# A change to a kernel

A Trainium2 kernel in Tile. Each change is traced through the code before it is run; then its result is given, and at the end why.

## The inputs

From the reference program:

~~~python
D_MODEL = 1024
BATCH = 1
SEQ = 512
DEPTH = 1
D_CONV = D_MODEL
CONV_K = 3
HEAD_DIM = 64
N_HEADS = D_MODEL // HEAD_DIM
N_KV_HEADS = 4
GROUP = N_HEADS // N_KV_HEADS
D_ATTN = N_HEADS * HEAD_DIM
D_KV = N_KV_HEADS * HEAD_DIM
WINDOW = 128
BLOCK = 128
ROPE_THETA = 10000.0
D_FF = 2816
N_MOD = 9
EPS = 1e-6
ADA_INIT = 0.5
NEG_INF = -1e30
IN_SPLITS = [D_CONV, D_CONV, D_CONV, D_ATTN, D_KV, D_KV, D_MODEL, D_MODEL]
IN_OFFSETS = [int(o) for o in np.cumsum(IN_SPLITS)[:-1]]
D_IN = int(sum(IN_SPLITS))
MEM_LEN = 256
MIX_WIDTH = D_MODEL
HGRN_WIDTH = MIX_WIDTH // 2
MLSTM_WIDTH = MIX_WIDTH - HGRN_WIDTH
HGRN_HEADS = 4
HGRN_HEAD_DIM = HGRN_WIDTH // HGRN_HEADS
MLSTM_HEADS = 4
MLSTM_HEAD_DIM = MLSTM_WIDTH // MLSTM_HEADS
CONV_WIDTH = 5
XATTN_HEADS = 4
XATTN_HEAD_DIM = D_MODEL // XATTN_HEADS
D_FF_2 = 4 * D_MODEL
CHUNK = 64
NORM_EPS = 1e-6
MLSTM_FGATE_BIAS = 3.0
D_IN_2 = 5 * HGRN_WIDTH + 4 * MLSTM_WIDTH + 4 * MLSTM_HEADS
_drawn_inputs = setup_inputs
def setup_inputs(seed=0):
    out = dict(first_inputs(seed))
    for name, value in second_inputs(seed + 1).items():
        if name != "x":
            out[name + "_2"] = value
    return out
def setup_inputs(seed=0):
    import zlib
    import numpy as np
    out = dict(_drawn_inputs(seed))
    spreads = {}
    factors = {'g_ffn1': 5.853,
     'sinks': 8.0,
     'g_ffn2': 6.203,
     'norm_xattn_2': 8.0,
     'norm_mem_2': 7.83,
     'hgrn_norm_2': 2.776,
     'mlstm_conv_b_2': 8.0,
     'mlstm_norm_2': 3.161,
     'norm_mlp_2': 6.451}
    for name, (base, spread) in spreads.items():
        noise = np.random.default_rng([zlib.crc32(name.encode()), seed]).standard_normal(out[name].shape)
        drawn = base * np.exp(spread * noise) if base else spread * noise
        out[name] = __import__('jax').numpy.asarray(drawn.astype(out[name].dtype))
    for name, factor in factors.items():
        out[name] = (out[name] * factor).astype(out[name].dtype)
    return out
~~~

## The kernel

This version passes the check below. Parts that the changes do not touch are left out, as marked.

~~~python
from contextlib import ExitStack, contextmanager, nullcontext
import numpy as np
import concourse.bacc as bacc
import concourse.bass as bass
import concourse.tile as tile
from concourse import mybir
from concourse.bass_utils import run_bass_kernel_spmd
F32 = mybir.dt.float32
F32R = mybir.dt.float32r
I32 = mybir.dt.int32
U8 = mybir.dt.uint8
AF = mybir.ActivationFunctionType
ALU = mybir.AluOpType
AX = mybir.AxisListType
S = 512
D = 1024
KT = 8
NB = 4
# ... lines 19 to 25 stand in the diff
N_AHEAD = 1
LATE = 4
SHIFT = {}
LATER = {"mix1": (34, 0), "ffn2": (36, 0), "mix2": (34, 0), "xat": (19, 51), "mlp": (22, 15), None: (14, 0)}
N_HALF = {"mix1": 5, "ffn2": 5, "mix2": 2, "xat": 2, "mlp": 2}
FIRST = {
    "mix1": [("w_in", 0, 8, 4096, 128), ("w_in", 0, 8, 4224, 128), ("w_in", 0, 4, 4352, 256)],
    "ffn2": [("w2_gu", 0, 8, 0, 128), ("w2_gu", 0, 8, 2816, 128), ("w2_gu", 0, 8, 128, 128)],
    "mix2": [("w_in_2", 0, 2, 3840, 272), ("w_in_2", 256, 2, 3840, 272), ("w_in_2", 512, 2, 3840, 272)],
    "xat": [("w_xq_2", 0, 8, 0, 128), ("w_xq_2", 0, 8, 128, 128), ("w_xq_2", 0, 8, 256, 128)],
    "mlp": [("w_up_2", 0, 8, 0, 128), ("w_up_2", 0, 8, 128, 128), ("w_up_2", 0, 8, 256, 128)],
}
NF = 3
MIX1 = (
    "q1 q0 a0 c0 u0 a1 a0 b0 a1 q2 q3 c1 a3 a2 u1 b1 a4 c2 a3 u2 a5 a4 b2 q4 a6 a5 q5 c3 a7 a6 a8 a7 a2 u3 b3 c4 "
    "u4 a9 a9 a8 ab b4 aa q6 q7 aa c5 ab u5 b5 ac c6 ad u6 b6 ae ad c7 u7 af b7 ae ac af")
MIX2 = (
    "k0 k1 t0 k4 k5 m0 m1 k2 m0 m1 k6 m1 m0 m0 k3 m0 m1 q0 m0 m1 m1 s0 m1 m0 m0 m1 k7 v0 m0 m1 m0 m1 m0 m1 m3 m2 "
    "m3 m2 v1 f0 m2 m2 m3 m3 s1 s2 m3 m3 m2 f4 m2 m2 m3 m2 m3 n0 m2 m3 m2 s3 f1 m3 m3 m2 s4 q1 f5 n0 f3 n1 n0 n1 "
    "f2 n0 n1 f6 q2 n0 n0 q3 n1 n1 o0 n0 n1 n0 n1 f7 n1 o1 n0 n0 n1 n3 n2 n0 n1 h2 o2 n2 n3 n1 o3 n2 n3 n2 n3 h0 "
    "n2 n3 n3 h3 h1 n3 n2 r0 g0 n2 n2 n2 n3 p0 g1 n3 n2 n3 p1 p2 n2 n3 g2 g3 p3")
START = (
    "c k k m N k k x 0 a M S 1 A K P a A a A a A a a A A k k K t k K w W k a A w W a A a A k a k A a k K A K a a "
    "w W F F A F F a k A A a k P F A k k P a F A F F")
W_SIZES = {
    "w_ada": (1024, 9216), "w1_gu": (1024, 5632), "w1_down": (2816, 1024),
    "w_in": (1024, 6656), "w_conv_proj": (1024, 1024), "w_attn_proj": (1024, 1024),
    "w_out": (1024, 1024), "w2_gu": (1024, 5632), "w2_down": (2816, 1024),
# ... lines 54 to 70 left out
N_ROW = 16 + 512 + 512 + 1024 + 16
class Body:
    def __init__(self, ctx, tc, w, xT, memT, cols, rows, tabs, masks, outT):
        self.tc, self.nc, self.w = tc, tc.nc, w
        self.xT, self.memT, self.cols, self.rows = xT, memT, cols, rows
# ... lines 76 to 81 left out
        self.const = pool("const", 1)
        self.actp = pool("actp", N_ACT)
        self.rawp = pool("rawp", N_RAW)
        self.whlp = pool("whlp", N_WHL)
        self.sqp = pool("sqp", 3)
        self.smallp = pool("smallp", 12)
        self.pp = pool("pp", 8 - N_PX, space=bass.MemoryType.PSUM)
        self.px = pool("px", N_PX, space=bass.MemoryType.PSUM)
        self.dram = pool("dram", 1, space=bass.MemoryType.DRAM)
        self.nhalf = 0
# ... lines 92 to 97 left out
    def T(self, dt=F32, n=512):
        return self.actp.tile([128, n], dt, tag="a", name="a")
# ... lines 100 to 102 left out
        return self.pp.tile([128, 512], F32, tag="p", name="p")
# ... lines 104 to 108 left out
    def raw(self, name, r0, nk, c0, ncol, spread=False):
        if (name, r0, c0) in self.loaded:
            return self.loaded.pop((name, r0, c0))
        out = []
        for k0, n in ((0, nk // 2), (nk // 2, nk // 2)) if spread else ((0, nk),):
            off = self.off[name]
            self.units[name].append((r0 + k0 * 128, n, c0, ncol))
            self.off[name] += 128 * n * ncol
            t = self.T() if spread else self.rawp.tile([128, 1024], F32, tag="raw", name="raw")
            t = t[:, 0:n * ncol]
            self.nc.sync.dma_start(t, self.w[name][off:off + 128 * n * ncol].rearrange("(p f) -> p f", p=128))
            out.append(t.rearrange("p (k c) -> p k c", k=n))
        return out
    def quarter(self, name, r0, c0):
        if (name, r0, c0) not in self.packed:
            self.packed[name, r0, c0] = self.off[name]
            self.units[name].append((r0, 4, c0, 256))
# ... lines 126 to 129 left out
        t = self.rawp.tile([128, 1024], F32, tag="raw", name="raw")[:, 0:1024]
        self.nc.sync.dma_start(t, self.quarter(*q))
        return t
    def add_q(self, t, *q):
        self.nc.gpsimd.dma_start(t, self.quarter(*q), accum_op=ALU.add)
    def split_q(self, src):
        t = self.whlp.tile([128, 2, 1024], F32R, tag="whl", name="whl")
# ... lines 137 to 141 left out
    def twist(self, h, full):
        nc = self.nc
        a, b = slice(0, 256), slice(256, 512)
        t1, n2, t3, t4, d = [], [], [], [], []
        def part(hi, lo, src, sl=slice(0, S)):
# ... lines 147 to 149 left out
        def step(k):
            f1, f2, w = full(k), full(k + 4), self.T()
            sl = (a, b)[k % 2]
            if k % 2 == 0:
                t4.append((self.T(F32R), self.T(F32R)))
                d.append((self.T(), self.T()))
# ... lines 156 to 160 left out
            hi, lo = part(self.T(F32R), self.T(F32R), w)
            n2.append((hi[:, a], lo[:, a]))
            t3.append((hi[:, b], lo[:, b]))
            if k % 2:
                part(*t4[k // 2], d[k // 2][1])
        def end():
            for k in range(4):
                t1.append(part(h[k][0], h[k][1], d[k // 2][0][:, (a, b)[k % 2]], b))
            q = [self.cut([t], u.start, u.stop)[0] for t in t4 for u in (a, b)]
            return self.cut(h[0:4], 0, 256), self.cut(h[4:8], 0, 256), self.cut(h[4:8], 256, 512), t1, n2, t3, q
        return step, end
    def product(self, bank, w, x, first=False):
        for i in range(2):
            for k in range(4):
                for n, (a, b) in enumerate(((0, 0), (0, 1), (1, 0))):
                    self.nc.tensor.matmul(bank[:, i * 256:i * 256 + 256], w[k][a][:, i * 128:i * 128 + 128], x[k][b],
                                          start=first and i == 0 and k == 0 and n == 0, stop=k == 3 and n == 2,
                                          skip_group_check=True)
    def unit(self, name, c1, c2, tw, evac, fills):
        nc = self.nc
        b11, b21, b22, t1, n2, t3, t4 = tw
        fills, n = list(fills), len(fills)
# ... lines 183 to 188 stand in the diff
        A, B, C, E = (self.ps() for _ in range(4))
        self.product(A, self.split_q(y), b11, True)
        self.add_q(y, name, 0, c2)
        s = self.T()
        nc.scalar.copy(s, A)
        self.product(B, self.split_q(z), b21, True)
        nc.vector.tensor_add(s, s, B)
        evac(0, 0, s)
        fill(1)
        self.product(E, w22, t4, True)
        w = self.split_q(x)
        self.add_q(x, name, 0, c1)
        self.product(C, w, t1, True)
        fill(2)
# ... lines 203 to 207 left out
        fill(3)
# ... lines 209 to 213 left out
        fill(4)
# ... lines 215 to 219 left out
    def weights(self, *q):
        return self.ready.pop(q) if q in self.ready else self.new_weights(*q)
    def new_weights(self, name, r0, nk, c0, ncol):
        t = self.whlp.tile([128, 2, 1024], F32R, tag="whl", name="whl")
        hi, lo = (t[:, i, 0:nk * ncol].rearrange("p (k c) -> p k c", k=nk) for i in range(2))
        k = 0
        for src in self.raw(name, r0, nk, c0, ncol):
            ks = slice(k, k + src.shape[1])
# ... lines 228 to 232 left out
    def mm3(self, out, lw, rx, ks=None):
        n = len(lw)
        for k in range(n) if ks is None else ks:
            for i, (a, b) in enumerate(((0, 0), (0, 1), (1, 0))):
# ... lines 237 to 240 left out
    def linear(self, name, c0, h, r0=0):
        if (name, c0) in self.begun:
            return self.begun.pop((name, c0))
        wt = self.weights(name, r0, len(h), c0, 128)
        p = self.ps()
        n = h[0][0].shape[-1]
        if self.nhalf and n == S:
            self.nhalf -= 1
            for a in range(0, S, S // 2):
                self.mm3(p[:, a:a + S // 2], wt, self.cut(h, a, a + S // 2))
        else:
            self.mm3(p[:, 0:n], wt, h)
        return p[:, 0:n]
    def lin_unit(self, name, c0, ncol, h, evac, r0=0):
        for j in range(c0, c0 + ncol, 128):
            evac(j // 128, self.linear(name, j, h, r0))
# ... lines 257 to 267 left out
        return self.tc.high_priority(offset=n) if n else nullcontext()
    def split_x(self, src):
        r, n = src.shape
        hi, lo = (self.T(F32R)[0:r, 0:n] for _ in range(2))
        with self.shift("split"):
            self.nc.scalar.copy(hi, src)
            self.nc.vector.tensor_sub(lo, src, hi.bitcast(F32))
        return hi, lo
    def res_add(self, j, p, sl, gt):
        x = self.x[j][:, sl]
        with self.shift("add"):
            if gt is None:
                return self.nc.vector.tensor_add(x, x, p)
            return self.nc.vector.scalar_tensor_tensor(x, p, gt(j), x, ALU.mult, ALU.add)
    def res_parts(self, name, r0, g, gt, c=None):
        n = 1024 // len(g)
        wt = {}
        def part(j):
# ... lines 286 to 290 left out
            return self.res_add(j, p, slice(0, S), gt)
        return [lambda j=j: part(j) for c0 in (range(0, D, n) if c is None else [c]) for j in range(c0 // 128, (c0 + n) // 128)]
# ... lines 293 to 296 left out
    def res_halves(self, name, r0, g, gt, after):
        wts = [self.weights(name, r0, 4, c0, 256) for c0 in range(0, D, 256)]
        for hf in range(2):
            sl = slice(hf * 256, hf * 256 + 256)
            p, n = {}, len(g)
            late = 0 if hf else LATE
            def part(j, ks):
                i = (j % 2) * 128
                self.mm3(p[j], self.cut(wts[j // 2], i, i + 128), self.cut(g, sl.start, sl.stop), ks)
            for j in range(late):
                p[j] = self.ps()[:, 0:256]
                part(j, range(n - 1))
            for j in range(KT):
                if j >= late:
                    p[j] = self.ps()[:, 0:256]
                part(j, range(n) if j >= late else [n - 1])
                self.res_add(j, p[j], sl, gt)
            if hf:
                for q in self.ahead[:N_AHEAD]:
                    self.ready[q] = self.new_weights(*q)
            after(hf)
        self.nhalf = self.halves
    def rsqrt(self, v, n, out=None):
# ... lines 320 to 322 left out
        nc.vector.tensor_scalar(y, t, -1.0, float(0x5F3759DF), ALU.mult, ALU.add)
        yf = y.bitcast(F32)
        for i in range(3):
            nc.vector.tensor_mul(w, yf, yf)
            nc.vector.scalar_tensor_tensor(w, w, -0.5, v, ALU.mult, ALU.mult)
            dst = yf if i < 2 or out is None else out
            nc.vector.scalar_tensor_tensor(dst, w, 1.5, yf, ALU.add, ALU.mult)
        return dst
# ... lines 331 to 344 left out
    def sq(self, tag="q"):
        return self.sqp.tile([128, 256], F32, tag=tag, name=tag)
    def mean_sq(self, x, wcol=None):
        nc = self.nc
        accs = [None, None]
        for k in range(KT):
            for i, s in enumerate([1.0] if wcol is None else [1.0, wcol(k)]):
                q = self.sq("qw"[i])
                nc.scalar.activation(q, x[k], AF.Square, scale=s)
                if 0 < k < KT - 1:
                    nc.vector.tensor_add(q, accs[i][0], q)
                if k < KT - 1:
                    accs[i] = [q]
                else:
                    accs[i].append(q)
# ... lines 360 to 368 left out
        nc.vector.tensor_scalar(v, p[:, 0:2], 1.0 / D, EPS, ALU.mult, ALU.add)
        if wcol is None:
            return v
        v2 = self.small(2)
        nc.vector.tensor_scalar(v2, p[:, 2:4], 1.0 / D, None, ALU.mult)
        return v, v2
    def bcast(self, r, pb=None):
        nc = self.nc
        dg = self.sq("t")
        nc.vector.tensor_tensor(
            dg.rearrange("p (b c) -> p b c", b=2), self.ident.unsqueeze(1).to_broadcast([128, 2, 128]),
            r.unsqueeze(2).to_broadcast([128, 2, 128]), ALU.mult)
        if pb is None:
            pb = self.psx()[:, 0:256]
        with self.at(1):
            nc.tensor.matmul(pb, self.ones, dg, start=True, stop=True)
# ... lines 385 to 391 stand in the diff
                if only is None or hf == 0:
                    rb["p"] = self.psx()
                rb[hf] = rb["p"][:, sl]
                with self.urgent(hf if only is None else None):
                    self.bcast(self.rsqrt(self.mean_sq([t[:, sl] for t in self.x]), 2), rb[hf])
                rb[2] = rb["p"]
            for k in range(KT) if only is None else [] if only == "stats" else [only]:
# ... lines 399 to 408 stand in the diff
        t = self.sq("t") if x.shape[-1] <= 256 else self.T()
        nc.vector.scalar_tensor_tensor(t, x, s, rb, ALU.mult, ALU.mult)
        hi, lo = hk[0][:, sl], hk[1][:, sl]
        if sh is None:
            nc.scalar.copy(hi, t)
            nc.vector.tensor_sub(lo, t, hi.bitcast(F32))
        else:
            nc.scalar.activation(hi, t, AF.Identity, bias=sh)
            nc.vector.scalar_tensor_tensor(lo, t, sh, hi.bitcast(F32), ALU.add, ALU.subtract)
            if whole is not None:
                nc.scalar.activation(whole[:, sl], t, AF.Identity, bias=sh)
    def norm_late(self, name, scol, stats, wide):
        nc = self.nc
        h = []
        rs = self.next_rs = self.const.tile([128, 4], F32, name=name)
        def half(hf):
            sl = slice(hf * 256, hf * 256 + 256)
            xs = [t[:, sl] for t in self.x]
            for k in range(KT):
                if hf == 0:
                    h.append((self.T(F32R), self.T(F32R)))
                hi, lo = (t[:, sl] for t in h[k])
                with self.shift(f"half{hf}"):
                    nc.scalar.activation(hi, xs[k], AF.Identity, scale=scol(k))
# ... lines 433 to 442 left out
    def norm_twice(self):
        nc = self.nc
        gg = self.const.tile([128, 8], F32, name="gg")
        nc.vector.tensor_mul(gg, self.col("g_final", 0, 8), self.col("norm_mix_2", 0, 8))
        r1 = self.const.tile([128, 4], F32, name="r1")
        def stats(xs, hf):
            m1, m2 = self.mean_sq(xs, lambda k: self.col("g_final", k))
            v = self.small(2)
            nc.vector.scalar_tensor_tensor(v, m1, EPS, m2, ALU.mult, ALU.add)
# ... lines 452 to 463 left out
        self.settle = [ready] + [lambda k=k: settle(k, k + 2) for k in range(0, KT, 2)]
        return self.norm_late("rs_mix", lambda k: gg[:, k:k + 1], stats, True)
    def spill(self, k0=0, k1=KT):
        if not hasattr(self, "x_d"):
            self.x_d = self.dram.tile([8, 128, S], F32, name="x_d")
        for k in range(k0, k1):
            self.nc.scalar.dma_start(self.x_d[k], self.x[k])
        if k1 == KT:
# ... lines 472 to 478 left out
    def unspill(self, ins):
        self.x = []
        for k in range(KT):
            t = self.T()
            self.load_after(t, self.x_d[k], ins)
            self.x.append(t)
    def setup(self):
        nc = self.nc
        self.ct = self.const.tile([128, N_COL], F32, name="ct")
        nc.sync.dma_start(self.ct, self.cols)
        self.ones = self.const.tile([128, 128], F32, name="ones")
        nc.vector.memset(self.ones, 1.0)
        self.ident = self.const.tile([128, 128], F32, name="ident")
        nc.sync.dma_start(self.ident, self.tabs[0, :, 0:128])
        self.gb = self.const.tile([128, 16], F32, name="gb")
        self.sinkt = self.const.tile([128, 16], F32, name="sinkt")
        self.mods = self.const.tile([128, 72], F32, name="mods")
        self.part = self.const.tile([128, 72], F32, name="part")
        self.sc = self.const.tile([128, 24], F32, name="scl")
# ... lines 498 to 508 stand in the diff
        nc = self.nc
        self.x = []
        for k in range(KT):
            t = self.T()
            nc.sync.dma_start(t, self.xT[k * 128:(k + 1) * 128, :])
            self.x.append(t)
    def late(self):
        nc = self.nc
        nc.sync.dma_start(self.sinkt, self.rows[:, 0:16])
        nc.sync.dma_start(self.gb, self.rows[:, 2064:2080])
        nc.vector.tensor_scalar(self.hb, self.col("b_in_2", 0, 36), 0.5, None, ALU.mult)
    def load_ada(self, m, early=False):
        if early:
# ... lines 522 to 529 stand in the diff
        self.off["w_ada"] += 128 * nk * 128
        if t is None:
            t = self.rawp.tile([128, 1024], F32, tag="raw", name="raw")
        t = t[:, 0:nk * 128]
        self.nc.sync.dma_start(t, self.w["w_ada"][off:off + 128 * nk * 128].rearrange("(p f) -> p f", p=128))
        return t
# ... lines 536 to 544 stand in the diff
            self.ada_finish(m // 8, 0, 8)
        elif 8 <= m < 16:
            self.ada_finish(1, m - 8, 1)
    def ada_finish(self, m, i, n):
        nc = self.nc
        blk, kind = divmod(m, 3)
        o = m * 8 + i
        c = self.mods[:, o:o + n]
        if kind == 1:
            g = ("g_ffn1", "g_mix", "g_ffn2")[blk]
            nc.vector.scalar_tensor_tensor(self.sc[:, blk * 8 + i:blk * 8 + i + n], c, 1.0, self.col(g, i, n),
                                           ALU.add, ALU.mult)
        elif kind == 2:
            nc.vector.tensor_scalar(c, c, 0.25 if blk != 1 else 0.5, None, ALU.mult)
    def mod_norm(self, blk, keep=False):
        return self.norm(lambda k: self.sc[:, blk * 8 + k:blk * 8 + k + 1],
                         lambda k: self.mods[:, blk * 24 + k:blk * 24 + k + 1], keep)
    def fill(self, n=1):
        for _ in range(n):
            if self.rest:
                self.rest.pop(0)()
    def load_mem(self):
        self.mem = []
        for k in range(0, KT, 2):
# ... lines 569 to 572 left out
    def mem_kv(self):
# ... lines 574 to 576 left out
        def scale():
            for k in range(0, KT, 2):
                t = self.T()
                for a in range(2):
                    nc.scalar.activation(t[:, a * 256:a * 256 + 256], m[k + a], AF.Identity,
                                         scale=self.col("norm_mem_2", k + a))
                    full.append(t[:, a * 256:a * 256 + 256])
        def split():
            for k in range(KT):
                t, g = self.T(F32R), self.col("norm_mem_2", k)
                hi, lo = t[:, 0:256], t[:, 256:512]
                nc.scalar.activation(hi, m[k], AF.Identity, scale=g)
                nc.vector.scalar_tensor_tensor(lo, m[k], g, hi.bitcast(F32), ALU.mult, ALU.subtract)
                h.append((hi, lo))
        self.kv_d = self.dram.tile([8, 128, 512], F32, name="kv_d")
        rcol = self.const.tile([128, 2], F32, name="rcol")
        self.rmem = rmem = self.const.tile([128, 256], F32, name="rmem")
# ... lines 594 to 596 left out
        def k_evac(j, p):
            t = self.sq("w")
            nc.scalar.copy(t, p)
            nc.scalar.dma_start(self.kv_d[j // 2, :, (j % 2) * 256:(j % 2) * 256 + 256], t)
        def v_evac(b, c0, p):
            c = c0 - 1024
            t = self.sq("w")
            nc.scalar.activation(t, p, AF.Identity, scale=rcol[:, b:b + 1])
            nc.scalar.dma_start(self.kv_d[4 + 2 * b + c // 512, :, c % 512:c % 512 + 256], t)
        def step(i, plain):
            c0 = i * 256
            if plain and not full:
                scale()
# ... lines 610 to 616 left out
            elif i < 4:
                for c in (c0, c0 + 128):
                    w = [v[:, k, :] for v in self.raw("w_xkv_2", 0, 8, c, 128) for k in range(v.shape[1])]
                    p = self.ps()[:, 0:256]
                    for k in range(KT):
                        nc.tensor.matmul(p, w[k], full[k], start=k == 0, stop=k == KT - 1)
                    k_evac(c // 128, p)
            else:
                w = [v[:, k, :] for r0 in (0, 512) for v in self.raw("w_xkv_2", r0, 4, c0, 256) for k in range(v.shape[1])]
                for b in range(2):
                    p = self.ps()[:, 0:256]
                    for k in range(KT):
                        nc.tensor.matmul(p, full[k][:, b * 128:b * 128 + 128], w[k],
                                         start=k == 0, stop=k == KT - 1)
                    v_evac(b, c0, p)
        return [lambda plain, i=i: step(i, plain) for i in range(8)], stats, split, scale
# ... lines 633 to 671 stand in the diff
            nc.vector.tensor_mul(th, th, pb)
            G[f] = self.split_x(th)
        tw = end()
        self.whole = None
        def evac_of(f):
            part = {}
            def evac(blk, hf, t):
                if blk == 0:
                    th = self.T()
                    nc.scalar.activation(th, t, AF.Tanh, scale=0.5)
                    nc.vector.scalar_tensor_tensor(t, th, 1.0, t, ALU.add, ALU.mult)
                part[blk, hf] = t
                if (1 - blk, hf) not in part:
                    return
                t, n = part.pop((0, hf)), part.pop((1, hf))
                nc.vector.scalar_tensor_tensor(t, t, -1.0, n, ALU.mult, ALU.mult)
                self.split_pair(G, f, hf, t)
            return evac
        fills = []
        for f in range(4, 22, 2):
            if f % 4 == 0:
                f0 = f - 4
                fills += self.res_parts(wdown, f0 * 128, [G[i] for i in range(f0, f0 + (4 if f < 20 else 2))], gt)
            n = 4 if f < 20 else 8
            self.unit(wgu, f * 128, D_FF + f * 128, tw, evac_of(f), fills[:n])
            fills = fills[n:]
        self.res_halves(wdown, 18 * 128, [G[f] for f in range(18, 22)], gt, after)
    def split_pair(self, G, f, hf, t):
        sl = slice(hf * 256, hf * 256 + 256)
        for i in range(2):
            if f + i not in G:
                G[f + i] = self.T(F32R), self.T(F32R)
            hi, lo = (u[:, sl] for u in G[f + i])
# ... lines 705 to 716 left out
    def mixer1(self, h, after):
# ... lines 718 to 723 left out
        def k_evac(j, p):
# ... lines 725 to 727 left out
            for e in range(2):
                u, o = slice(64 * e, 64 * e + 64), slice(64 - 64 * e, 128 - 64 * e)
# ... lines 730 to 733 left out
            kd.append((kh, kl))
# ... lines 735 to 740 left out
        def q_lin(t):
            sw, a = self.rope(self.linear("w_in", 3072 + t * 128, h), cos, sin)
            nc.vector.tensor_add(a, a, sw)
            Q[t] = self.T(F32R), self.T(F32R)
            for e in range(2):
                u, o = slice(64 * e, 64 * e + 64), slice(64 - 64 * e, 128 - 64 * e)
                nc.scalar.copy(Q[t][e][u, :], a[u, :])
                nc.vector.tensor_sub(Q[t][e][o, :], a[u, :], Q[t][e][u, :].bitcast(F32))
        def attn(t0, b):
# ... lines 750 to 765 left out
            for e in range(2):
                for i in range(2):
                    c0 = i * 256
                    nc.vector.tensor_tensor_reduce(
                        out=sc[e][:, c0 + ks:c0 + 256], in0=pe[e][:, c0:c0 + 256 - ks],
                        in1=am[:, ks:256], op0=ALU.add, op1=ALU.max, scale=0.125, scalar=NEG,
# ... lines 772 to 789 left out
            for kb in ([b - 1, b] if b else [b]):
# ... lines 791 to 799 left out
                parts.append((kb, t))
            o_ps = self.psx()[:, 0:256]
            for e in range(2):
                for i, (kb, t) in enumerate(parts):
# ... lines 804 to 806 left out
            for i in range(2):
                hi, lo = O[t0 + i]
                sl = slice(b * 128, b * 128 + 128)
# ... lines 810 to 813 left out
        def conv(j):
            def c():
                hold[j] = self.T()
                nc.scalar.copy(hold[j], self.linear("w_in", 1024 + j * 128, h))
            def u():
                nc.vector.tensor_mul(hold[j], hold[j], self.linear("w_in", 2048 + j * 128, h))
            def b():
                cu, y = hold.pop(j), self.T()
                wc = [self.col("conv_w", t * 8 + j) for t in range(3)]
                nc.vector.tensor_scalar(y, cu, wc[2], None, ALU.mult)
                nc.vector.scalar_tensor_tensor(y[:, 1:S], cu[:, 0:S - 1], wc[1], y[:, 1:S], ALU.mult, ALU.add)
                nc.vector.scalar_tensor_tensor(y[:, 2:S], cu[:, 0:S - 2], wc[0], y[:, 2:S], ALU.mult, ALU.add)
                nc.vector.tensor_mul(y, y, self.linear("w_in", j * 128, h))
                yc.append(self.split_x(y))
                self.fill(2)
# ... lines 829 to 839 left out
        def merge(j):
            tc, ta = self.T(), self.T()
            nc.scalar.activation(tc, self.linear("w_in", 4608 + j * 128, h), AF.Tanh, scale=0.5)
            nc.vector.scalar_tensor_tensor(tc, tc, 1.0, self.linear("w_conv_proj", j * 128, yc), ALU.add, ALU.mult)
            nc.scalar.activation(ta, self.linear("w_in", 5632 + j * 128, h), AF.Tanh, scale=0.5)
            nc.vector.scalar_tensor_tensor(ta, ta, 1.0, self.linear("w_attn_proj", j * 128, om), ALU.add, ALU.mult)
            ins = nc.vector.tensor_add(ta, ta, tc)
            mg.append(self.split_x(ta))
            self.fill(2)
            return ins
        gt = lambda j: self.mods[:, 40 + j:41 + j]
        for j in range(KT):
# ... lines 852 to 855 left out
        self.res_full("w_out", 0, mg[0:4], gt)
        self.res_halves("w_out", 512, mg[4:8], gt, after)
    def head_norm(self, o3):
        nc = self.nc
        sq, ss = self.T(), self.small(4)
        sq3 = sq.rearrange("p (b c) -> p b c", b=4)
# ... lines 862 to 864 left out
        nc.vector.tensor_scalar(v, ss, 1.0 / 128, EPS, ALU.mult, ALU.add)
# ... lines 866 to 868 left out
        for b in range(NB):
            nc.tensor.transpose(p[:, b * 128:(b + 1) * 128], sq[:, b * 128:(b + 1) * 128], self.ident)
        nc.scalar.copy(sq, p)
        return sq
    def silu_evac(self, p, bias_half):
        nc = self.nc
        z, th = self.T(), self.T()
        nc.vector.scalar_tensor_tensor(z, p, 0.5, self.rb, ALU.mult, ALU.mult)
        nc.scalar.activation(z, z, AF.Identity, bias=bias_half)
        nc.scalar.activation(th, z, AF.Tanh)
        nc.vector.scalar_tensor_tensor(th, th, 1.0, z, ALU.add, ALU.mult)
        return th
    def gates(self, gt):
        nc = self.nc
        p = self.psx()
        for b in range(NB):
            nc.tensor.transpose(p[:, b * 128:b * 128 + 128], gt[:, b * 128:b * 128 + 128], self.ident)
# ... lines 886 to 888 left out
        nc.scalar.activation(e, ab, AF.Exp, scale=-1.0)
# ... lines 890 to 898 left out
        scan(Fc, lf, ALU.add)
# ... lines 900 to 902 left out
        nc.scalar.activation(e[0:64, :], e[0:64, :], AF.Exp, scale=-1.0)
# ... lines 904 to 906 left out
        nm = self.split_x(nm)
        t = self.T()
        out = [nm] + [t[:, i * 256:i * 256 + 256].rearrange("p (b c) -> p b c", b=4) for i in range(2)]
        def turn():
            for i, src in enumerate((g, e)):
# ... lines 912 to 919 left out
        live = list(range(len(gens)))
# ... lines 921 to 935 left out
    def mlstm(self, hd, G, q, k, vm, mk):
        nc = self.nc
        nm, ga, gd = G
        cs = 0.25 * 128.0 ** -0.5
        Sd = {}
        for d in range(2):
# ... lines 942 to 947 left out
            nc.vector.tensor_tensor(dg.rearrange("p (b c) -> p b c", b=4),
                                    pn.rearrange("p (b c) -> p b c", b=4),
                                    mk[:, d * 128:d * 128 + 128].unsqueeze(1).to_broadcast([128, 4, 128]),
                                    ALU.add)
            for i in range(NB):
# ... lines 953 to 955 left out
                lo, hi = ((i + 1) * 128, S) if d == 0 else (0, i * 128)
# ... lines 957 to 960 left out
        for i in range(NB):
            pq = self.psx()
            nc.tensor.matmul(pq, k[:, i * 128:(i + 1) * 128], q, start=True, stop=True)
            for d in range(2):
                lo, hi = (i * 128, S) if d == 0 else (0, (i + 1) * 128)
# ... lines 966 to 990 left out
    def hgrn(self, hd, q, F, K, vh, lmk):
# ... lines 992 to 1001 left out
        for b in range(NB):
            sl = slice(b * 128, b * 128 + 128)
# ... lines 1004 to 1008 left out
        for lv in range(9):
            B = 1 << lv
            n = S // B
            if lv < 7:
                p = self.psx()
                for b in range(NB):
                    sl = slice(b * 128, b * 128 + 128)
# ... lines 1016 to 1019 left out
            elif lv == 7:
                p = self.psx()
                for n_, (s, t) in enumerate(((0, 1), (2, 3), (1, 0), (3, 2))):
# ... lines 1023 to 1051 left out
            if lv == 0:
                f0, f1 = (t.rearrange("p (n t) -> p n t", t=2) for t in F)
                nc.vector.tensor_mul(free[0][:, 0:256], f1[:, :, 0], f0[:, :, 1])
                nc.vector.tensor_mul(free[0][:, 256:512], f0[:, :, 0], f1[:, :, 1])
                tot = free.pop(0)
            elif lv < 7:
                tv = tot.rearrange("p (d n t) -> p d n t", d=2, t=2)
                tot = free.pop(0)
# ... lines 1060 to 1076 left out
    def prep2(self):
        nc = self.nc
        self.lbt = lbt = self.const.tile([128, 48], F32, name="lbt")
# ... lines 1080 to 1085 left out
        nc.vector.tensor_scalar(lbt[:, 24:32], lbt[:, 0:8], -0.5, 0.5, ALU.mult, ALU.add)
        nc.vector.tensor_scalar(lbt[:, 32:40], lbt[:, 24:32], -1.0, None, ALU.mult)
        nc.vector.tensor_add(lbt[:, 40:48], lbt[:, 24:32], lbt[:, 0:8])
        self.lmk = lmk = self.const.tile([128, 7, 128], U8, name="lmk")
# ... lines 1090 to 1093 left out
        self.pick = self.const.tile([128, 64], F32R, name="pick")
        nc.scalar.copy(self.pick, self.ident[:, 0:64])
        self.mng = mng = self.const.tile([128, 4], F32, name="mng")
        nc.vector.tensor_scalar(mng, self.col("mlstm_norm_2", 0, 4), 0.5, None, ALU.mult)
    def mixer2(self, h, after):
# ... lines 1099 to 1103 left out
        nc.sync.dma_start(bh, self.rows[:, 16:528])
        nc.sync.dma_start(bm, self.rows[:, 528:1040])
        gt = self.T()
        nc.gpsimd.memset(gt, 0.0)
# ... lines 1108 to 1110 left out
        def vm_evac(b, c0, p):
            hh = (c0 - 3584) // 128
            v3 = vm[b][:, 0:516].rearrange("p (h c) -> p h c", h=4)[:, hh:hh + 2, 0:128]
            if p.shape[-1] > 256:
                nc.vector.scalar_tensor_tensor(
                    gt[:, b * 128:b * 128 + 128].rearrange("p (g c) -> p g c", g=4)[:, :, 0:4],
                    p[:, 256:272].rearrange("p (g c) -> p g c", g=4), rs[:, b:b + 1],
                    self.gb.rearrange("p (g c) -> p g c", g=4), ALU.mult, ALU.add)
            nc.vector.scalar_tensor_tensor(v3, p[:, 0:256].rearrange("p (h c) -> p h c", h=2), rs[:, b:b + 1],
                                           bm[:, hh * 128:hh * 128 + 256].rearrange("p (h c) -> p h c", h=2),
                                           ALU.mult, ALU.add)
        def vh_evac(b, c0, p):
            o = c0 - 1536
            nc.vector.scalar_tensor_tensor(vh[b][:, o:o + 256], p, rs[:, b:b + 1], bh[:, o:o + 256],
                                           ALU.mult, ALU.add)
        def qk_tile(i):
            m, y, z = self.T(), self.T(), self.T()
            j = 20 + i
            nc.vector.tensor_mul(m, self.linear("w_in_2", j * 128, h), rb)
            nc.scalar.activation(m, m, AF.Identity, bias=self.col("b_in_2", j))
            wc = [self.col("mlstm_conv_w_2", t * 8 + i) for t in range(5)]
            nc.vector.tensor_scalar(y, m, wc[2], self.col("mlstm_conv_b_2", i), ALU.mult, ALU.add)
            for t in (0, 1, 3, 4):
                d = t - 2
                lo, hi = max(0, -d), min(S, S - d)
                nc.vector.scalar_tensor_tensor(y[:, lo:hi], m[:, lo + d:hi + d], wc[t], y[:, lo:hi],
                                               ALU.mult, ALU.add)
            nc.scalar.activation(z, y, AF.Tanh, scale=0.5)
            nc.vector.scalar_tensor_tensor(z, z, 1.0, y, ALU.add, ALU.mult)
            return z
        def q_tile(i):
            return self.silu_evac(self.linear("w_in_2", i * 128, h), self.hb[:, i:i + 1])
        def f_tile(i):
# ... lines 1144 to 1148 left out
            nc.vector.tensor_mul(t, self.linear("w_in_2", j * 128, h), rb)
            nc.scalar.activation(t, t, AF.Tanh, scale=0.5, bias=self.hb[:, j:j + 1])
            t2 = t.rearrange("p (n t) -> p n t", t=2)
            for e in range(2):
                f, k = (x[d ^ e ^ y].rearrange("p (n t) -> p n t", t=2)[:, :, e] for y, x in ((1, fk[hd][0]), (0, fk[hd][1])))
                nc.scalar.activation(f, t2[:, :, e], AF.Identity, bias=lbt[:, 40 + i:41 + i], scale=lbt[:, 24 + i:25 + i])
                nc.scalar.activation(k, t2[:, :, e], AF.Identity, bias=lbt[:, 24 + i:25 + i], scale=lbt[:, 32 + i:33 + i])
# ... lines 1156 to 1158 left out
        G, turn = self.gates(gt)
        vh = [self.T() for _ in range(NB)]
        self.tok_unit("w_in_2", 3584, h, vm_evac)
        qk, q, on, gn, gs, mout, hout, mark = {}, {}, {}, {}, {}, [], [], {}
        def mo(i):
            t = self.T()
            nc.vector.tensor_mul(t, self.linear("w_in_2", 4112 + i * 128, h), rb)
            nc.scalar.activation(t, t, AF.Tanh, scale=0.5, bias=self.hb[:, 32 + i:33 + i])
            nc.scalar.activation(t, t, AF.Identity, bias=mng[:, i:i + 1], scale=mng[:, i:i + 1])
            nc.vector.tensor_mul(t, t, on[i])
            mout.append(self.split_x(t))
        def hg(i):
            t = self.silu_evac(self.linear("w_in_2", (16 + i) * 128, h), self.hb[:, 16 + i:17 + i])
            gs[i] = t
            mark[0] = nc.scalar.activation(t, t, AF.Identity, scale=self.col("hgrn_norm_2", i))
        def gate(i):
            nc.vector.tensor_mul(gs[i], gs[i], gn[i])
            hout.append(self.split_x(gs[i]))
        def part(i):
            self.kv_mark = self.res_full("w_out_2", 512, mout, None, i * 256)
        gens = {}
        def step(name, i):
            if (name, i) not in gens:
                gens[name, i] = (self.mlstm(i, G, qk[i], qk[i + 4], vm, mk) if name == "m" else
# ... lines 1183 to 1187 left out
        do = {"k": lambda i: qk.update({i: qk_tile(i)}), "q": lambda i: q.update({i: q_tile(i)}), "f": f_tile,
              "t": lambda i: turn(), "s": lambda i: self.settle[i](), "r": lambda i: self.unspill(mark[0]),
              "v": lambda i: self.tok_unit("w_in_2", 1536 + 256 * i, h, vh_evac),
              "o": mo, "h": hg, "g": gate, "p": part,
# ... lines 1192 to 1194 left out
        self.res_halves("w_out_2", 0, hout, None, after)
    def xattn(self, h, after):
        nc = self.nc
        rs16 = self.const.tile([128, 4], F32, name="rs16")
        nc.vector.tensor_scalar(rs16, self.rs, 1.0 / 16, None, ALU.mult)
        kt, vt = [], []
        for i in range(4):
# ... lines 1202 to 1205 left out
            t = self.split_x(t)
            kt += [self.cut([t], 0, 256), self.cut([t], 256, 512)]
        vr = []
        for i in range(4):
            t = self.T()
            self.load_after(t, self.kv_d[4 + i], self.kv_mark)
            vr.append(t)
        om = []
        Q = {}
        def q_lin(i):
            Q[i] = self.split_x(self.linear("w_xq_2", i * 128, h))
        def head(hd):
            q = [Q.pop(2 * hd), Q.pop(2 * hd + 1)]
            es = []
            for bp in range(0, NB, 2):
# ... lines 1221 to 1229 left out
                for i in range(2):
                    nc.scalar.activation(e[:, i * 256:i * 256 + 256], sp[:, i * 256:i * 256 + 256], AF.Exp,
                                         bias=mx[:, 2 + i:3 + i], scale=rs16[:, bp + i:bp + i + 1],
# ... lines 1233 to 1237 left out
                es.append(e)
                yield
            ptt = []
            for kk in range(2):
# ... lines 1242 to 1245 left out
                ptt.append(self.split_x(pt))
            while vr:
                vt.append(self.split_x(vr.pop(0)))
            yield
            for dd in range(2):
# ... lines 1251 to 1253 left out
                om.append(self.split_x(po))
# ... lines 1255 to 1262 left out
        self.res_halves("w_xo_2", 512, om[4:8], None, after)
    def mlp(self, h, after):
        nc = self.nc
        rb = self.rb
        G = {}
        def up(f):
            t = self.T()
            nc.vector.scalar_tensor_tensor(t, self.linear("w_up_2", f * 128, h), 0.0, rb, ALU.max, ALU.mult)
            nc.scalar.activation(t, t, AF.Square)
            G[f] = self.split_x(t)
        def evac_of(f):
            def evac(blk, hf, t):
# ... lines 1275 to 1278 left out
                self.split_pair(G, f + 2 * blk, hf, t)
            return evac
        def full(k):
            t = self.T()
            nc.scalar.activation(t, self.x[k], AF.Identity, scale=self.col("norm_mlp_2", k))
            return t
        step, end = self.twist(h, full)
        for f in range(4):
            step(f)
            up(f)
        tw = end()
        for f in range(4, 32, 4):
            self.unit("w_up_2", f * 128, f * 128 + 256, tw, evac_of(f),
                      self.res_parts("w_down_2", (f - 4) * 128, [G.pop(i) for i in range(f - 4, f)], None))
        self.res_halves("w_down_2", 28 * 128, [G[f] for f in range(28, 32)], None, after)
    def finish(self):
        nc = self.nc
        def out(hf, rb):
            sl = slice(hf * 256, hf * 256 + 256)
            for k in range(KT):
# ... lines 1299 to 1302 left out
        def half(hf):
# ... lines 1304 to 1311 left out
            else:
                first.append(rb)
        return None, half
    def dump(self):
        def half(hf):
            sl = slice(hf * 256, hf * 256 + 256)
            for k in range(KT):
                self.nc.sync.dma_start(self.outT[k * 128:(k + 1) * 128, sl], self.x[k][:, sl])
        return None, half
    def start(self, steps, norm, first, kv_l, early):
        first, wt, n_w = list(first), [], 0
        kv = h = half = None
        for o in steps:
            if kv_l is None and o in "mktMNSPK":
                continue
            if o == "m":
                self.load_mem()
                units, stats, split, scale = self.mem_kv()
# ... lines 1330 to 1336 left out
            elif o == "a":
                self.load_ada(early.pop(0), True)
# ... lines 1339 to 1342 left out
            elif o in "kt":
                q = kv_l.pop(0)
                self.loaded["w_xkv_2", q[0], q[2]] = self.raw("w_xkv_2", *q, o == "t")
            elif o in "MN":
                (split if o == "M" else scale)()
            elif o == "S":
                stats()
            elif o in "PK":
                units.pop(0)(o == "K")
            elif o == "A":
                self.fill()
            elif o in "01":
                half(int(o), "stats")
            elif o == "W":
                n, c0 = first[len(wt)]
                wt.append(self.weights(n, 0, 8, c0, 128))
            elif o == "F":
# ... lines 1360 to 1363 left out
                for j, q in enumerate(first):
                    self.mm3(self.begun[q], wt[j], h + [None] * (7 - k), [k])
        return h
    def plain_start(self, norm, with_kv):
        self.silu_c()
        self.late()
        self.fill(72)
        if with_kv:
            self.load_mem()
            units, stats, _, _ = self.mem_kv()
            stats()
            for f in units:
                f(False)
        self.load_x()
        h, half = norm()
        half(0)
        half(1)
        self.nhalf = 4
# ... lines 1382 to 1388 stand in the diff
        early = [j * 8 + k for k in range(KT) for j in range(2)]
        order = early + list(range(16, 72))
        first = [(f * 128, j * D_FF) for f in range(2) for j in range(2)]
        first = [("w1_gu", a + b) for a, b in first][:NF]
        kv_l = [(0, 8, c0, 128) for c0 in range(0, 1024, 128)]
        kv_l += [(r0, 4, c0, 256) for c0 in range(1024, 2048, 256) for r0 in (0, 512)]
        todo = [p for p in ph if p not in ("kv", "fin")]
        self.rest = [lambda m=m: self.ada(m) for m in order]
        if todo[0] == "ffn1":
            h = self.start(START.split() + ["l"], norms["ffn1"], first, kv_l if "kv" in ph else None, early)
        else:
            h = self.plain_start(norms[todo[0]], "kv" in ph)
        for i, p in enumerate(todo):
            if p == "mix1":
                self.fill(max(0, len(self.rest) - 24))
            if p == "ffn2":
                self.fill(72)
            if p == "ffn2" or (i == 0 and "mix2" in todo):
                self.prep2()
            self.rs = self.next_rs
            nxt = todo[i + 1] if i + 1 < len(todo) else None
            self.phase, self.next_phase = p, nxt
            self.ahead, self.halves = FIRST.get(nxt, []), N_HALF.get(nxt, 0)
            if i + 1 < len(todo):
                nh, nhalf = norms[todo[i + 1]]()
            else:
                nh, nhalf = self.finish() if phases is None or "fin" in phases else self.dump()
            if p == "mix1":
                self.spill()
# ... lines 1418 to 1424 stand in the diff
def tables():
    t = np.zeros((4, 128, 512), np.float32)
    i = np.arange(128)
    t[0, :, 0:128] = np.eye(128)
    t[0, :, 128:256] = np.where(i[:, None] <= i[None, :], 0.0, NEG)
    t[0, :, 256:384] = np.where(i[:, None] >= i[None, :], 0.0, NEG)
    inv = np.float32(1.0) / (np.float32(10000.0) ** (np.arange(0, 64, 2, dtype=np.float32) / np.float32(64)))
    ang = np.arange(S, dtype=np.float32)[None, :] * inv.astype(np.float32)[:, None]
    c, s = np.cos(ang).astype(np.float32), np.sin(ang).astype(np.float32)
    t[1] = np.concatenate([c, c, c, c])
    t[2] = np.concatenate([-s, s, -s, s])
    t[3, :, 0:128] = np.where(i[None, :] > i[:, None], 0.0, NEG)
    t[3, :, 128:256] = np.where(i[None, :] <= i[:, None], 0.0, NEG)
# ... lines 1438 to 1442 left out
def build(phases=None):
# ... lines 1444 to 1447 left out
    xT = dt("in_xT", [D, S])
    memT = dt("in_memT", [D, 256])
    cols = dt("in_cols", [128, N_COL])
    rows = dt("in_rows", [128, N_ROW])
    tabs = dt("in_tabs", [4, 128, 512])
    masks = dt("in_masks", [128, 896])
    outT = dt("outT", [D, S], F32, "ExternalOutput")
    with tile.TileContext(nc) as tc, ExitStack() as ctx:
        b = Body(ctx, tc, w, xT, memT, cols, rows, tabs, masks, outT)
        b.run(phases)
    return nc, b.units
def pack(units, a):
# ... lines 1460 to 1484 left out
    for n, k in COLS:
        v = a[n].reshape(-1)[:k * 128]
        cols.append(v.reshape(k, 128).T)
# ... lines 1488 to 1498 left out
~~~

## The check

Each version is built for the chip and then run in the instruction-level simulator with its race detector on. The run must end, and the outputs must be finite and agree with the reference within bounds. A version can fail by a data race, a semaphore race, a deadlock, NaN or inf, wrong values, a read of memory that it has not written, or a refusal by the build. The simulator fills memory that was never written with NaN and refuses most reads of bytes that still belong to an earlier tile. Tile gives a tile its slot at its first write; tiles of one tag take their slots in the order in which the code first writes them, while other ready work may be reordered; a deadlock over slots is found when the kernel is built.

## Change 1, to the kernel above

~~~diff
--- before.py
+++ after.py
@@ -19,7 +19,7 @@
 D_FF = 2816
 EPS = 1e-6
 NEG = -1e30
-N_ACT = 61
+N_ACT = 59
 N_RAW = 5
 N_WHL = 6
 N_PX = 2
@@ -183,6 +183,8 @@
         def fill(i):
             while fills and n - len(fills) < n * i / 4:
                 fills.pop(0)()
+            if i < 4:
+                self.fill()
         x, y, z = self.load_q(name, 512, c2), self.load_q(name, 0, c1), self.load_q(name, 512, c1)
         w22 = self.split_q(x)
         self.add_q(x, name, 0, c2)
@@ -385,7 +387,8 @@
         return pb
     def norm(self, scol, shcol=None, keep=False):
         h, rb = [], {}
-        self.whole = []
+        if keep:
+            whole = self.whole = []
         def half(hf, only=None):
             sl = slice(hf * 256, hf * 256 + 256) if hf < 2 else slice(0, S)
             if only in (None, "stats"):
@@ -399,10 +402,10 @@
                 if hf != 1:
                     h.append((self.T(F32R), self.T(F32R)))
                     if keep:
-                        self.whole.append(self.T())
+                        whole.append(self.T())
                 with self.shift(f"half{hf}"):
                     self.scaled(h[k], sl, self.x[k][:, sl], scol(k), rb[hf], shcol(k) if shcol else None,
-                                self.whole[k] if keep else None)
+                                whole[k] if keep else None)
         return h, half
     def scaled(self, hk, sl, x, s, rb, sh, whole=None):
         nc = self.nc
@@ -498,11 +501,10 @@
         self.hb = self.const.tile([128, 36], F32, name="hb")
     def silu_c(self):
         nc = self.nc
-        self.cact = [self.T(), self.T()]
-        for i in range(2):
-            nc.sync.dma_start(self.cact[i], self.rows[:, 1040 + i * 512:1552 + i * 512])
+        self.cact = self.const.tile([128, 1024], F32, name="cact")
+        nc.sync.dma_start(self.cact, self.rows[:, 1040:2064])
         for i in range(4):
-            c, th = self.cact[i // 2][:, (i % 2) * 256:(i % 2) * 256 + 256], self.sq("t")
+            c, th = self.cact[:, i * 256:i * 256 + 256], self.sq("t")
             nc.scalar.activation(th, c, AF.Tanh, scale=0.5)
             nc.vector.scalar_tensor_tensor(c, th, 1.0, c, ALU.add, ALU.mult)
     def load_x(self):
@@ -522,8 +524,7 @@
             self.loaded[m] = [self.ada_raw(m, i * 4, 4, self.T()) for i in range(2)]
         if m in self.loaded:
             return self.loaded[m]
-        t = self.ada_raw(m, 0, 8)
-        return [t[:, 0:512], t[:, 512:1024]]
+        return [self.ada_raw(m, 0, 8)]
     def ada_raw(self, m, k0, nk, t=None):
         off = self.off["w_ada"]
         self.units["w_ada"].append((k0, nk, m * 128, 128))
@@ -536,9 +537,11 @@
     def ada(self, m):
         nc = self.nc
         acc = self.col("b_ada", m)
-        for i, t in enumerate(self.load_ada(m)):
-            dst = self.mods[:, m:m + 1] if i else self.part[:, m:m + 1]
-            nc.vector.tensor_tensor_reduce(out=t, in0=t, in1=self.cact[i], op0=ALU.mult, op1=ALU.add,
+        ts = self.load_ada(m)
+        n = 1024 // len(ts)
+        for i, t in enumerate(ts):
+            dst = self.mods[:, m:m + 1] if i == len(ts) - 1 else self.part[:, m:m + 1]
+            nc.vector.tensor_tensor_reduce(out=t, in0=t, in1=self.cact[:, i * n:i * n + n], op0=ALU.mult, op1=ALU.add,
                                            scale=0.5, scalar=acc, accum_out=dst)
             acc = dst
         if m >= 16 and m % 8 == 7:
@@ -633,39 +636,12 @@
     def ffn(self, h, wgu, wdown, gt, after):
         nc = self.nc
         G = {}
-        def up(f):
-            pa = self.linear(wgu, f * 128, h)
-            pb = self.linear(wgu, D_FF + f * 128, h)
-            th = self.T()
-            nc.scalar.activation(th, pa, AF.Tanh, scale=0.5)
-            nc.vector.scalar_tensor_tensor(th, th, 1.0, pa, ALU.add, ALU.mult)
-            nc.vector.tensor_mul(th, th, pb)
-            G[f] = self.split_x(th)
-            if f > 3:
-                self.fill(2 if f < 8 else 1)
-        def down(f0, nf):
-            g = [G.pop(f) for f in range(f0, f0 + nf)]
-            for j in range(KT):
-                self.res_add(j, self.linear(wdown, j * 128, g, f0 * 128), slice(0, S), gt)
-                self.fill()
-        for f in range(8):
-            up(f)
-        for f0 in (0, 6):
-            down(f0, 6)
-            for f in range(f0 + 8, f0 + 14):
-                up(f)
-        down(12, 6)
-        for f in range(20, 22):
-            up(f)
-        self.res_halves(wdown, 18 * 128, [G[f] for f in range(18, 22)], gt, after)
-    def ffn_blocks(self, h, wgu, wdown, gt, after):
-        nc = self.nc
-        G = {}
         step, end = self.twist(h, self.whole.__getitem__)
         for f in range(4):
             pa = self.linear(wgu, f * 128, h)
             pb = self.linear(wgu, D_FF + f * 128, h)
             step(f)
+            self.fill(2)
             th = self.T()
             nc.scalar.activation(th, pa, AF.Tanh, scale=0.5)
             nc.vector.scalar_tensor_tensor(th, th, 1.0, pa, ALU.add, ALU.mult)
@@ -1382,7 +1358,7 @@
         return h
     def run(self, phases=None):
         ph = phases or "kv ffn1 mix1 ffn2 mix2 xat mlp".split()
-        norms = {"ffn1": lambda: self.mod_norm(0), "mix1": lambda: self.mod_norm(1), "ffn2": lambda: self.mod_norm(2, True),
+        norms = {"ffn1": lambda: self.mod_norm(0, True), "mix1": lambda: self.mod_norm(1), "ffn2": lambda: self.mod_norm(2, True),
                  "mix2": self.norm_twice, "xat": lambda: self.gain_norm("norm_xattn_2", False),
                  "mlp": lambda: self.gain_norm("norm_mlp_2", True)}
         self.setup()
@@ -1418,7 +1394,7 @@
             if p == "ffn1":
                 self.ffn(h, "w1_gu", "w1_down", lambda j: self.mods[:, 16 + j:17 + j], nhalf)
             elif p == "ffn2":
-                self.ffn_blocks(h, "w2_gu", "w2_down", lambda j: self.mods[:, 64 + j:65 + j], nhalf)
+                self.ffn(h, "w2_gu", "w2_down", lambda j: self.mods[:, 64 + j:65 + j], nhalf)
             else:
                 {"mix1": self.mixer1, "mix2": self.mixer2, "xat": self.xattn, "mlp": self.mlp}[p](h, nhalf)
             h = nh
~~~

### Trace

**Step 1. The hunks.**
- a. `N_ACT` goes from 61 to 59: tag "a" has two fewer slots of 2080 bytes per partition (its largest tile is `self.T(n=520)`).
- b. `unit.fill(i)` also calls `self.fill()` for `i < 4`, which pops `ada` closures (tag "raw", `mods`).
- c. `norm` sets `self.whole` only under `keep`, and `half` uses a local `whole`.
- d. `cact` becomes one const tile `[128, 1024]`, loaded from `rows[:, 1040:2064]`.
- e. `load_ada` returns one piece of 1024 columns for a late `m`.
- f. `ada` loops over one or two pieces, with the last piece going to `mods`.
- g. The old `ffn` is removed. `ffn_blocks` takes its name and gains `self.fill(2)` after `step(f)`.
- h. The ffn1 norm gets `keep=True`: eight more "a" tiles.
- i. ffn2 calls `ffn`.

**Step 2. Space (a, d).** **Step 2. Space (a, d).** The pool loses 2 × 2080 = 4160 bytes per partition. The const tile adds 1024 × 4 = 4096 bytes. The total falls by 64 bytes.

**Step 3. `cact` and `ada` (d, e, f).**
- The old loads covered 1040:1552 and 1552:2064. The new load covers the same columns in the same order.
- The silu loop writes columns 0:256 up to 768:1024 in place, after the DMA.
- Early `m` has two pieces, `n = 512`. Piece 0 goes to `part[:, m]` and piece 1 to `mods[:, m]`, as before.
- Late `m` has one piece, `n = 1024`, `scalar=acc` from `b_ada`, and `dst = mods[:, m]`.
- Both operands are fp32 in SBUF, of shape `[128, 1024]`, starting at partition 0. The sum is the same.

**Step 4. `whole` (c, h).**
- `run` builds the next norm before the phase body. For ffn1 the next norm is `mod_norm(1)` with `keep=False`.
- The old line would have emptied `self.whole` there. The new guard leaves the ffn1 list in place.
- In START the halves "0" and "1" are stats only. The per-k call under "F" is among the lines left out. With `hf = 2` it would cover `slice(0, S)` and write all of `whole[k]`.
- For ffn2, `self.whole` is set at the start of mix1, after ffn1's `self.whole = None`, and is filled by `after`. `twist` binds `__getitem__` to the filled list, so that read has its writer.

**Step 5. Is the gate `mods[:, 16:24]` written before `gt(j)` reads it?**
- `order` is `early` (16 entries, m = 0..15) followed by 16..71.
- The "A" tokens in START number 1 in the first group, 1 after "K P a", then "A A", then "A A A" before "k k K t", then 1 in "k a A w W", which makes 8.
- Next come "a A A" (10), "k A a" (11), "K A K" (12), "F F A F F" (13), "k A A a" (15), "F A k" (16) and "F A F F" (17).
- Seventeen pops cover m = 0..15 and m = 16, provided the left-out branches pop nothing more.
- The f loop adds 4 × 2 = 8 pops, m = 17..24. `ada(23)` meets `m >= 16 and m % 8 == 7` and calls `ada_finish(2, 0, 8)`, which scales columns 16..23 by 0.25.
- The first `res_add` with `gt` runs inside `unit` at f = 4, after this loop. The gate is written and scaled by then.

**Step 6. Total pops in ffn1.**
- `unit` runs for f = 4, 6, …, 20, which is 9 calls. The printed calls `fill(1)`, `fill(2)`, `fill(3)` pop one each, and `fill(4)` pops none.
- That gives 27 pops, m = 25..51. If the unchanged hunk lines held a `fill(0)`, there would be more pops, and they would come earlier.
- The mix1 norm reads `mods[:, 24:32]` and `sc[:, 8:16]`, which `ada(39)` finishes. The mix1 gate needs m = 47. All are traced before `res_halves` calls `after`.
- At mix1, 20 entries remain, so `fill(max(0, 20 - 24))` is a no-op. `fill(72)` clears the rest before ffn2, where the new fills find `self.rest` empty.
- The ffn2 norm needs m ≤ 63 by the end of mix1. `merge` alone pops 16, reaching m = 67.

**Step 7. Raw slots (b).**
- `unit` holds x, y, z in tag "raw", which has 5 slots. An `ada` tile is one more, released by its own DVE reduce.
- That reduce reads only its tile, `cact` and `ct`.
- The `res_parts` fills take one raw tile at a time, freed by the split into "whl".
- First writes follow code order, and each earlier `ada` or `res_parts` raw tile is freed by work traced before the next request. The peak is at most 4 of 5.
- `add_q` accumulates into x and y, which are tiles tracked for dependencies. The `ada` tile is a different slot.

**Step 8. PSUM in ffn1.**
- Tag "p" has 6 banks. With `NF = 3`, three begun banks wait from START: gate 0, up 0 and gate 1.
- f = 0 pops two of them. f = 1 pops one and allocates one.
- `begun` is keyed `(name, c0)` with c0 = 0, 2816, 128, matching the `linear` calls.
- `pa` and `pb` are read after `step(f)` and two `ada` calls on VectorE. Those calls depend on no PSUM tile, so the banks drain.
- The kv steps in START that follow the first "F" take `ps()` from the three spare banks, unchanged by the diff.

**Step 9. Slots of tag "a": can 59 run out?**
- `cact` was last read by `ada(71)`. In the old code it held two slots through ffn1 and into mix1.
- For ffn1 and early mix1 the budget is therefore neutral. For ffn2, mix2, xat and mlp it drops from 61 to 59.

START:
- x takes 8, h grows to 16 and `whole` to 8, which makes 32.
- Memory takes 4, its split 8 and its scaled copy 4, which makes at most 16 until the last K or P.
- The last "P" comes after six "F". At that point h and `whole` hold 18, so the sum is at most 8 + 18 + 16 = 42.
- Early `ada` tiles cost 2 for each pending "a", plus 2 for each "t" load. That stays below 59.

ffn, twist loop:
- x 8, h 16 and `whole` 8 make 32.
- Each pair of steps adds t4 2 and d 2. Each step adds hi/lo 2 and G 2, plus the transient w and th.
- After four steps that is 32 + 8 + 16 = 56, less the `whole` tiles already released by `step(k)`, two per step. The peak is about 48 to 50.

ffn, units:
- x 8, h 16, n2/t3 8 and t4 4 make 36. G takes up to 16 with old and new groups together, and the `s`/`th` temporaries about 5. That is about 57.
- Lines 203 to 219 and 705 to 716 are left out, so the count is approximate.

mix2 depends on the order in MIX2 and on generators that are left out. Its peak cannot be formed.

**Step 10. Weight packing.** `units` and `off` are recorded as the code is traced, and `pack` follows them. For `w1_gu`, `quarter` and `raw` share `off` just as they do for `w2_gu`. `load_q` for the columns f·128 and 2816 + f·128 spans 256 columns, and the last, at f = 20, ends at 2816 and 5632. These are in range.

**Step 11. Weighing.**
- No read lacks a writer in the printed lines.
- The riskiest new access is `gt(j)` on `mods[:, 16:24]` in the first `unit`. It is closed by `self.fill(2)` in the four-trip loop, which reaches `ada(23)` with one pop to spare.
- The open risk is a slot deadlock in tag "a". The later phases lose two slots, and the ffn estimate sits within a few slots of 59. It is possible, but no printed count shows it.
- A second, smaller risk is rounding from the block scheme now used in ffn1 with the scaled `g_ffn1`.
- The forecast is a pass, with a deadlock found at build time as the likeliest failure.

Verdict before the run: it passes the check (chance of passing: 60 in 100).

### Result

The version deadlocked.

~~~text
DeadlockException: Deadlock detected!
Tile a_7515 (needed by I-7608, InstActivation from kernel.py::820) is waiting for a slot of tag 'a' (without tag= or offset=, a tile's tag is its name) of pool 'actp' (bufs=59); all of that tag's slots are held by a_4166, a_4167, a_4172, a_4173, a_4178, a_4179, a_4184, a_4185, a_4190, a_4191, a_4196, a_4197, a_4202, a_4203, a_4208, a_4209, a_4828, a_4829, a_4830, a_4831, a_5022, a_5023, a_5301, a_5302, a_5315, a_5316, a_5317, a_5318, a_5514, a_5515, a_5760, a_5761, a_5762, a_5763, a_5910, a_5911, a_6119, a_6120, a_6401, a_6402, a_6415, a_6416, a_6417, a_6418, a_6565, a_6566, a_6755, a_6756, a_ [cut]
Tile p_7783 (needed by I-7784, InstMatmult from kernel.py::239) is waiting for a slot of tag 'p' (without tag= or offset=, a tile's tag is its name) of pool 'pp' (bufs=6); all of that tag's slots are held by p_7583, p_7614, p_7652, p_7683, p_7714, p_7745.
Tile whl_7989 (needed by I-7992, InstTensorCopy from kernel.py::231) is waiting for a slot of tag 'whl' (without tag= or offset=, a tile's tag is its name) of pool 'whlp' (bufs=6); all of that tag's slots are held by whl_7778, whl_7809, whl_7840, whl_7871, whl_7923, whl_7956.
Tile raw_8071 (needed by I-8072, InstDMACopy from kernel.py::119) is waiting for a slot of tag 'raw' (without tag= or offset=, a tile's tag is its name) of pool 'rawp' (bufs=5); all of that tag's slots are held by raw_7990, raw_8023, raw_8056, raw_8061, raw_8066.
If the tiles on a line above must be live at the same time, raise bufs= for their tag or give some of them another tag.
  line 1472, in kernel: nc, units = build()
  line 1431, in build: with tile.TileContext(nc) as tc, ExitStack() as ctx:
~~~

## Trying a fix

Tile a_7515 is `ta` of `merge`; the tag "a" line, cut after 48 full names, shows all 59 slots held. `h`, `yc` and `om` hold 16 each. Five `mg` pairs and `tc` likely make 59, so `ta` of `merge(5)` has none. With 61, `merge(5)` peaks at 48 + 10 + 3, and `tc` of `merge(6)` fits at 48 + 12 + 1. Its consumed banks let all `merge(7)` products into the six "p" banks, which releases the 48. `cact` was no constant cost: its two slots returned after `ada(71)`, so `N_ACT = 59` set this off. A repair must supply 61 slots without more space. Dropping one 4096-byte raw slot nearly pays for two; the traced raw peak is four. Mending `merge` alone would leave later phases short.

~~~diff
--- before.py
+++ after.py
@@ -20,6 +20,6 @@
 EPS = 1e-6
 NEG = -1e30
-N_ACT = 59
-N_RAW = 5
+N_ACT = 61
+N_RAW = 4
 N_WHL = 6
 N_PX = 2
~~~

Mixer 1 gets its 61 slots back, and later phases keep the number they had before the change. The space total grows by 64 bytes: two slots of 2080 bytes against one of 4096. The new risk is tag "raw": `START` holds up to four `k` loads, and `unit` holds x, y, z, or x, y and one passing tile, so four is exactly enough in printed lines. Left-out lines may hold a fifth, and rounding in the block form of ffn1 is untested. Chance of passing: 66 in 100.

The patched version passed the check.

The run confirms that 61 "a" slots and four "raw" slots suffice; the patched version was not run on a chip. The patch cures the fault, keeps `cact` constant and gives up one raw slot of load-ahead.

The cause is wrong that "A repair must supply 61 slots": keeping the `merge` sums unsplit would need fewer in `mixer1`. "Mending `merge` alone would leave later phases short" was tested by no run and guesses at left-out lines.

## Why change 1 failed

A slot returns only after its tile's last access, which for these tiles is the last reader. The inputs of `merge` are read on every trip, so only matmuls run ahead into free PSUM banks can release them early. Before the change, 61 slots just reached that point, because the two `self.T()` tiles of `cact` had returned theirs after `ada(71)`. In this kernel a const tile, alone in its tag and in a pool that stays open to the end, never gives its bytes back.

On a chip. The build stops while the instructions are being ordered, so no program exists and nothing reaches a chip.

The trace in hindsight. Step 9 named the right risk but never counted `mixer1`. It says "For ffn1 and early mix1 the budget is therefore neutral. For ffn2, mix2, xat and mlp it drops from 61 to 59", which leaves late mix1 in neither list. It formed counts only for START and `ffn`, although `merge` and its growing `mg.append(self.split_x(ta))` are printed.

Step 6 says "`merge` alone pops 16, reaching m = 67" and misses `self.fill(2)` in the conv step `b`. In either version `fill(max(0, len(self.rest) - 24))` leaves at most 24 entries at mix1. Eight conv steps pop 16 of them and `merge` j = 0 to 3 pop the rest, so in the old code `cact` is dead before the peak at `merge(5)`.

Step 9 also miscounts START: five "F" precede the last "P", not six. The "A" groups of step 5 do not match the printed START either, which has no group "A A A" before "k k K t" and 16 "A" tokens in all, not 17. With 16 the f loop ends exactly at `ada(23)`, so the gate is written before `unit`, but "one pop to spare" is wrong and the 20 of step 6 is 21; the deadlock rests on none of them.

Step 7's bound of 4 of 5 raw slots agrees with the patched version, which passes with four.

The rounding risk of step 11 stands in the patched version too, which met the bounds in the simulator.

To carry over. When a temporary moves from a shared tag to a const tile and the tag's `bufs` shrinks to pay for it, find the temporary's last reader and count the tag's live tiles in every later stretch, including the rest of the same phase. For a loop that piles up results while its inputs stay live, check whether the remaining matmuls fit the PSUM banks at the trip where the slots run out. If the space must be paid for, look for a tag whose counted peak is below its `bufs`.
